# A change to a kernel

A Trainium2 kernel in raw Bass. Each change is traced through the code before it is run; then its result is given, and at the end why.

## The inputs

From the reference program:

~~~python
D_MODEL = 1024
BATCH = 1
SEQ = 512
DEPTH = 1
PLE_DIM = 256
A_HEADS = 8
A_HEAD_DIM = 64
A_WIDTH = A_HEADS * A_HEAD_DIM
DILATED_PATTERNS = ((128, 1), (512, 4), (2048, 16))
ATT_BLOCK = 128
B_HEADS = 4
B_HEAD_DIM = 128
B_WIDTH = B_HEADS * B_HEAD_DIM
CONV_WIDTH = 4
DELTA_CHUNK = 64
MIX_WIDTH = A_WIDTH + B_WIDTH
IN_SIZES = (A_WIDTH, A_WIDTH, A_WIDTH, B_WIDTH, B_WIDTH, B_WIDTH, B_WIDTH, B_HEADS, B_HEADS)
IN_COLS = sum(IN_SIZES)
N_EXPERTS = 32
TOP_K = 4
D_EXPERT = D_MODEL
SWIGLU_LIMIT = 7.0
SWIGLU_ALPHA = 1.702
MOE_BLOCK = 128
LN_EPS = 1e-5
RMS_EPS = 1e-6
L2_EPS = 1e-6
DEEPNORM_ALPHA = (2.0 * DEPTH) ** 0.25
DEEPNORM_BETA = (8.0 * DEPTH) ** -0.25
kernel_name = "hymba_dilated_deltanet_moe_deepnorm"
~~~

The reference program's inputs, by name, type and shape:

~~~text
x: float32 [1, 512, 1024]
p: float32 [1, 1, 512, 256]
w_in: float32 [1, 1024, 3592]
conv_w: float32 [1, 4, 1536]
a_log: float32 [1, 4]
dt_bias: float32 [1, 4]
gnorm_w: float32 [1, 128]
w_out: float32 [1, 1024, 1024]
ln1_g: float32 [1, 1024]
ln1_b: float32 [1, 1024]
w_router: float32 [1, 1024, 32]
b_router: float32 [1, 32]
w_gate_up: float32 [1, 32, 1024, 2048]
b_gate_up: float32 [1, 32, 2048]
w_down: float32 [1, 32, 1024, 1024]
b_down: float32 [1, 32, 1024]
w_ple_gate: float32 [1, 1024, 1024]
b_ple_gate: float32 [1, 1024]
w_ple_proj: float32 [1, 256, 1024]
ln2_g: float32 [1, 1024]
ln2_b: float32 [1, 1024]
~~~

## The kernel

This version passes the check below. Parts that the changes do not touch are left out, as marked.

~~~python
import math
from contextlib import ExitStack
import numpy as np
import concourse.bass as bass
from concourse import mybir
F32 = mybir.dt.float32
F32R = mybir.dt.float32r
BF16 = mybir.dt.bfloat16
I32 = mybir.dt.int32
U32 = mybir.dt.uint32
ALU = mybir.AluOpType
ACT = mybir.ActivationFunctionType
AX = mybir.AxisListType
P = 128
SEQ = 512
D = 1024
NT = SEQ // P
KD = D // P
HA, EA = 8, 64
HB = 4
# ... lines 21 to 23 left out
FE = 1024
KF = FE // P
TW = 2 * FE
# ... lines 27 to 30 left out
LEVELS = 7
NBLK = 7
SLOTS = 3
BLK = KD * 512
CAP = SEQ
SKIP = 1 << 20
C_IDENT, C_ONES, C_UPPER, C_NEGM, C_STRICT = 0, 128, 256, 384, 512
C_STRIP = 640
C_LEVEL = C_STRIP + SEQ
C_ESEL = C_LEVEL + LEVELS * P
C_EBASE = C_ESEL + NE
C_TOTAL = C_EBASE + NE
def constants():
# ... lines 44 to 51 left out
    count = np.zeros((P, SEQ))
    for window, dil in ((128, 1), (512, 4), (2048, 16)):
        count += (dist >= 0) & (dist % dil == 0) & (dist <= window // dil * dil)
    c[:, C_STRIP:C_STRIP + SEQ] = np.where(count > 0, np.log(np.maximum(count, 1)), NEG)
    for lv in range(LEVELS):
# ... lines 57 to 63 stand in the diff
def table_rows():
    t = np.zeros((P, NE * CAP // P * 4), np.int32)
    t[:, 0::4] = SKIP
    t[:, 1::4] = SKIP
    return t
# ... lines 69 to 75 left out
def hybrid_layer(nc, x, xT, pT, w_in, conv_w, a_log, dt_bias, gnorm_w, w_out, ln1_g, ln1_b,
                 w_router, b_router, w_gate_up, b_gate_up, w_down, b_down,
                 w_ple_gate, b_ple_gate, w_ple_proj, ln2_g, ln2_b, consts, table0, pay0, out):
    ctx = ExitStack()
    with ctx:
        def sb(name, shape, dt=F32):
            return ctx.enter_context(nc.sbuf_tensor(name, shape, dt))
        def sem(name):
            return ctx.enter_context(nc.semaphore(name))
# ... lines 85 to 89 left out
        with nc.sbuf_tensor("W", [P, 3 * FE * KD], F32) as W:
            pass
        WR = sb("WR", [P, 3 * FE * KD], F32R)
        def w_in_view(ring, s):
            return ring[:, s * BLK:(s + 1) * BLK].rearrange("p (k n) -> p k n", k=KD)
        w_in_raw = [w_in_view(W, s) for s in range(SLOTS)]
# ... lines 96 to 98 left out
        gu_tile = [W[:, k * 2 * FE:(k + 1) * 2 * FE] for k in range(KD)]
        dn_tile = [W[:, (2 * KD + k) * FE:(2 * KD + k + 1) * FE] for k in range(KF)]
        LT = W[:, 0:2048].rearrange("p (h n) -> p h n", h=HB)
        KB = W[:, 2048:4096].rearrange("p (h n) -> p h n", h=HB)
        KDEC = W[:, 4096:6144].rearrange("p (h n) -> p h n", h=HB)
        VB = W[:, 6144:8192].rearrange("p (h n) -> p h n", h=HB)
        AT = W[:, 8192:10240].rearrange("p (h n) -> p h n", h=HB)
# ... lines 106 to 112 stand in the diff
        ZT = sb("ZT", [P, NT, SEQ])
        S2 = sb("S2", [P, 3, SEQ])
        with ExitStack() as front:
            def sf(name, shape):
                return front.enter_context(nc.sbuf_tensor(name, shape, F32))
            with nc.sbuf_tensor("XA", [P, KD, SEQ], F32) as XA:
# ... lines 119 to 121 left out
            PT = sf("PT", [P, 4, SEQ])
            DT = sf("DT", [P, 12, SEQ])
            VT = sf("VT", [P, NT, SEQ])
        w_hi = sb("w_hi", [P, 2, TW], F32R)
        w_lo = sb("w_lo", [P, 2, TW], F32R)
# ... lines 127 to 133 left out
        X1T = DT[:, 4:12, :]
# ... lines 135 to 138 left out
        def y_in(t, k):
            tile = ((6, 7), (9, 10), (5, 8), (11, 6))[t][k // 2]
            return W[:, tile * TW + (k % 2) * D:tile * TW + (k % 2 + 1) * D]
        C = sb("C", [P, C_TOTAL])
        ident = C[:, C_IDENT:C_IDENT + P]
        ones = C[:, C_ONES:C_ONES + P]
        upper = C[:, C_UPPER:C_UPPER + P]
        negm = C[:, C_NEGM:C_NEGM + P]
        strict = C[:, C_STRICT:C_STRICT + P]
        w_ba = sb("w_ba", [P, KD, 2 * HB])
        w_ba_hi, w_ba_lo = (sb(n, [P, KD, 2 * HB], F32R) for n in ("w_ba_hi", "w_ba_lo"))
        cw = sb("cw", [P, 12, 4])
        na = sb("na", [P, HB])
        dtb = sb("dtb", [P, HB])
        nw = sb("nw", [P, P])
        w_rt = sb("w_rt", [P, KD, NE])
# ... lines 155 to 161 stand in the diff
        BAT = S2[0:2 * HB, 2, :]
        BETA, GG, GC, GL, EGC, EGL, EKD, BKE, XX, E1, SP1 = cols[2:13]
        nmax, den, rden = (small[:, 208 + 32 * j:240 + 32 * j] for j in range(3))
        MS, RSD = cols[19], cols[20]
        stat = small[:, 336:336 + 12]
# ... lines 167 to 192 left out
        bias_t = C[0:3, C_STRIP:C_STRIP + FE].bitcast(BF16)
        ones3 = sb("ones3", [3, P], BF16)
        PS = ctx.enter_context(nc.psum_tensor("PS", [P, 8, 512], F32))
        PROJ_BANK = (4, 6)
        SUM_BANK = (2, 3, 4, 5, 0, 1, 6, 7)
        bank = [PS[:, b, :] for b in range(8)]
        ld_c, ld_xa, ld_xb, ld_small, ld_bgu = (sem(n) for n in ("ld_c", "ld_xa", "ld_xb", "ld_small", "ld_bgu"))
# ... lines 200 to 207 stand in the diff
        ld_bias, ld_xslot, st_out = (sem(n) for n in ("ld_bias", "ld_xslot", "st_out"))
        ld_y = [[sem(f"ld_y{t}_{pair}") for pair in range(2)] for t in range(NT)]
        (split_done, x_hi, x_lo, wi_hi, wi_lo, proj_done, evac_done, conv_done, ba_split, ba_mm, ba_rows, ba_done, silu_done,
# ... lines 211 to 217 stand in the diff
         ple_gmm, ple_mm, ple_sig, ple_read, rows_ready, tab_done,
         dch, ach) = (sem(n) for n in (
            "split_done x_hi x_lo wi_hi wi_lo proj_done evac_done conv_done ba_split ba_mm ba_rows ba_done silu_done "
# ... lines 221 to 227 stand in the diff
            "ple_gmm ple_mm ple_sig ple_read rows_ready tab_done dch ach").split())
        (xg_zero, gathered, xgt_mm, xh_ready, xl_ready, hi_ready, lo_ready, hi_used, w_used, h_read, g_ready, sig_ready, m_ready,
         act_ready, at_mm, ah_ready, al_ready, y_evac, y_sent, dg_ready, gi_ready,
         fin_pair, fin_rstd, fin_scaled, fin_done, fin_last, pool_steps) = (sem(n) for n in (
            "xg_zero gathered xgt_mm xh_ready xl_ready hi_ready lo_ready hi_used w_used h_read g_ready sig_ready m_ready "
# ... lines 233 to 237 left out
        w_pg_k = w_ple_gate[0].rearrange("(k p) n -> p k n", p=P)
        w_pj_k = w_ple_proj[0].rearrange("(k p) n -> p k n", p=P)
        gu_d = w_gate_up[0].rearrange("e (k p) n -> e k p n", p=P)
        dn_d = w_down[0].rearrange("e (q j p) n -> e q p j n", p=P, j=2)
        dn_raw = [W[:, (KD + q) * TW:(KD + q + 1) * TW] for q in range(KF // 2)]
        dn_pair = [t.rearrange("p (j n) -> p j n", j=2) for t in dn_raw]
# ... lines 244 to 260 left out
        def _(sp):
# ... lines 262 to 265 left out
            sp.dma_start(C[:, :], consts).then_inc(ld_c, 16)
# ... lines 267 to 283 left out
            for j in range(SLOTS, NBLK):
                sp.wait_ge(proj_done, 4 * (j - SLOTS + 1))
                sp.dma_start(w_in_raw[j % SLOTS], w_in_k[:, :, j * 512:(j + 1) * 512]).then_inc(ld_w[j % SLOTS], 16)
            sp.wait_ge(proj_done, 28)
            sp.wait_ge(nrm_mm, 8)
            sp.dma_start(W[:, 16384:24576].rearrange("p (k n) -> p k n", k=KD), w_out_k).then_inc(ld_wout, 16)
            sp.wait_ge(o_mm, HA)
            sp.dma_start(PJ[0], w_pj_k[:, :, 0:512]).then_inc(ld_ple, 16)
            sp.wait_ge(dp_la, HB)
            sp.wait_ge(dp_qdec, HB)
            sp.dma_start(X1, x.rearrange("(t p) n -> p t n", p=P)).then_inc(ld_x, 16)
            sp.wait_ge(dp_lt, 2 * HB)
# ... lines 296 to 326 stand in the diff
                for k in range(KD):
                    sp.wait_ge(lo_ready, before + k + 1)
                    sp.dma_start(gu_tile[k], gu_d[e, k]).then_inc(ld_gu[k], 16)
                    if k == 2:
                        sp.wait_ge(w_used, before + 1)
                        sp.dma_start(bias_t, bias_parts[e]).then_inc(ld_bias, 16)
            def load_down(e, before):
                for q in range(KF // 2):
                    sp.wait_ge(lo_ready, before + q + 1)
                    sp.dma_start(dn_pair[q], dn_d[e, q]).then_inc(ld_dn[q], 16)
# ... lines 337 to 339 left out
            with sp.Fori(2, NE - 1) as i:
# ... lines 341 to 345 left out
            with sp.If(n_extra > 0):
                with sp.Fori(0, n_extra) as j:
# ... lines 348 to 350 left out
                    sp.dma_start(xslot[:, :], table[bass.ds(row, P), :]).then_inc(ld_xslot, 16)
# ... lines 352 to 354 left out
            sp.dma_start(X1C, x1_cols).then_inc(ld_ple, 16)
            sp.dma_start(PG[1], w_pg_k[:, :, 512:1024]).then_inc(ld_ple, 16)
            sp.dma_start(LN2[:, 0, :], ln2_g.partition_broadcast(P)).then_inc(ld_ln2, 16)
            sp.dma_start(LN2[:, 1, :], ln2_b.partition_broadcast(P)).then_inc(ld_ln2, 16)
# ... lines 359 to 373 left out
        def _(pe):
            mm, tr = nc.tensor.matmul, nc.tensor.transpose
            def project(g):
# ... lines 377 to 379 left out
                for half in range(2):
                    if g == 0:
                        pe.wait_ge(x_lo, half + 1)
                    if j == 0:
                        pe.wait_ge(wi_lo, 2 * blk + half + 1)
# ... lines 385 to 392 left out
                last.then_inc(proj_done, 1)
# ... lines 394 to 432 left out
            for m in range(16):
                if m == 3:
                    pe.wait_ge(gates_f, 1)
                    mm(bank[7][:, 0:16], upper, GG, start=True, stop=True)
                    mm(bank[7][:, 16:32], ones, GG, start=True, stop=True).then_inc(gc_mm, 1)
# ... lines 438 to 447 left out
            for n in range(8):
# ... lines 449 to 452 left out
                mm(bank[SUM_BANK[n]], ones, SQ[:, n, :], start=True, stop=True).then_inc(nrm_mm, 1)
# ... lines 454 to 465 left out
            def grams(h):
                a = 4 * (h % 2)
                pe.wait_ge(dp_kb, h + 1)
                if h >= 2:
                    pe.wait_ge(dp_lt, 2 * (h - 1))
                for t in range(NT):
                    s = slice(t * P, (t + 1) * P)
                    mm(bank[a + 2][:, s], DT[:, 4 + h, s], QK[:, h, s], start=True, stop=True)
                    last = mm(bank[a + 3][:, s], DT[:, 4 + h, s], DT[:, h, s], start=True, stop=True)
# ... lines 475 to 477 left out
                for t in range(NT):
                    s = slice(t * P, (t + 1) * P)
                    tr(bank[a][:, s], DT[:, 4 + h, s], ident)
                    last = tr(bank[a + 1][:, s], DT[:, 8 + h, s], ident)
                last.then_inc(dp_tr, 1)
            spread(0)
            spread(1)
            for h in range(HB):
# ... lines 486 to 497 stand in the diff
                                  DD[:, h, c, 0, :], start=True, stop=True)
                    last.then_inc(inv_a, 1)
                def correct(h):
                    pe.wait_ge(inv_t1, lv * HB + h + 1)
                    pe.wait_ge(dd_ready, lv * HB + h + 3)
                    for c in range(NT):
                        b = bank[3 * (h % 2) + 1 + c // 2]
                        o = (c % 2) * 2 * P
                        mm(b[:, o:o + P], DD[:, h, c, 1, :], T1[:, h, c * P:(c + 1) * P], start=True, stop=True)
                        last = mm(b[:, o + P:o + 2 * P], T1[:, h, c * P:(c + 1) * P], DD[:, h, c, 1, :],
                                  start=True, stop=True)
                    last.then_inc(inv_b, 1)
                times_l(0)
                times_l(1)
                correct(0)
                times_l(2)
                correct(1)
# ... lines 515 to 522 stand in the diff
                    last = mm(bank[6 + h % 2][:, c * P:(c + 1) * P], KB[:, h, c * P:(c + 1) * P], DD[:, h, c, 1, :],
                              start=True, stop=True)
                last.then_inc(w_mm, 1)
            pe.wait_ge(w_evac, HB)
            pe.wait_ge(st_zero, 1)
            pe.wait_ge(dp_qdec, HB)
            def scan(c):
# ... lines 530 to 533 left out
                for h in range(HB):
                    hs = slice(h * P, (h + 1) * P)
                    mm(bank[0][:, hs], DD[:, h, c, 1, :], VB[:, h, s], start=True, stop=False)
# ... lines 537 to 543 left out
                if c >= 2:
                    pe.wait_ge(y_norm, c - 1)
# ... lines 546 to 557 left out
            def mix(c):
                s = slice(c * P, (c + 1) * P)
                if c == 0:
                    pe.wait_ge(ld_wout, 16)
# ... lines 562 to 564 left out
                for half in range(2):
                    for k in range(KD):
                        y = MXA[:, k, s] if k < 4 else MXB[:, k - 4, s]
                        last = mm(bank[5 + half], y, dn_tile[k][:, half * 512:(half + 1) * 512],
                                  start=(k == 0), stop=(k == KD - 1))
                last.then_inc(mix_mm, 1)
            def x1_transpose(t):
                pe.wait_ge(x1_ready, t + 1)
                for q in range(2):
                    if t or q:
                        pe.wait_ge(xt_evac, 2 * t + q)
                    for j in range(4):
# ... lines 577 to 582 stand in the diff
            scan(2)
            mix(0)
            y_transpose(1)
            scan(3)
            mix(1)
            x1_transpose(0)
            y_transpose(2)
            mix(2)
            x1_transpose(1)
# ... lines 592 to 597 stand in the diff
                last = mm(bank[0][0:NE, :], w_rt[:, k, :], X1T[:, k, :], start=(k == 0), stop=(k == KD - 1))
            last.then_inc(rt_t, 1)
            pe.wait_ge(rt_biased, 1)
# ... lines 601 to 621 stand in the diff
                    for q in range(2):
                        mm(bank[6 + q], gT[:, s], b_dn[:, q * 512:(q + 1) * 512], start=True, stop=True)
                elif n >= 2:
                    pe.wait_ge(ple_read, n - 1)
# ... lines 626 to 632 stand in the diff
                    mm(bank[1][:, t * NE:(t + 1) * NE], ones, memb[:, s, :], start=(s == 0), stop=False)
                mm(bank[1][:, t * NE:(t + 1) * NE], strict, memb[:, t, :], start=(t == 0), stop=True)
            for s in range(NT):
                last = mm(bank[1][:, 4 * NE:5 * NE], ones, memb[:, s, :], start=(s == 0), stop=(s == NT - 1))
            last.then_inc(pos_mm, 1)
            pe.wait_ge(gm_ready, 1)
            for t in range(NT):
                last = tr(bank[0][0:NE, t * P:(t + 1) * P], gmat[:, t, :], ident)
            last.then_inc(gT_mm, 1)
            def transpose_rows(i, src, done, first_bank=6):
                for q in range(2):
                    for j in range(4):
                        k = 4 * q + j
                        last = tr(bank[first_bank + q][:, j * P:(j + 1) * P], src[:, k * P:(k + 1) * P], ident)
# ... lines 647 to 704 left out
            pe.wait_ge(ple_sig, NT)
# ... lines 706 to 737 left out
        def _(act):
            A = nc.scalar.activation
            chain = [0]
            def link(ins):
                chain[0] += 1
                ins.then_inc(ach, 1)
                act.wait_ge(ach, chain[0])
            def w_in_upper(blk):
                for half in range(2):
                    ks = slice(4 * half, 4 * half + 4)
                    if blk == 0:
                        act.wait_ge((ld_xa, ld_xb)[half], 32)
                        A(XTH[:, ks, :], XA[:, ks, :], ACT.Copy).then_inc(x_hi, 1)
                    else:
                        act.wait_ge(ld_w[blk % SLOTS], w_in_loads(blk))
                    if blk >= 2:
                        act.wait_ge(proj_done, 4 * (blk - 1))
                    A(w_in_hi[blk % 2][:, ks, :], w_in_raw[blk % SLOTS][:, ks, :], ACT.Copy).then_inc(wi_hi, 1)
# ... lines 756 to 759 left out
            A(w_ba_hi[:, :, :], w_ba[:, :, :], ACT.Copy).then_inc(ba_split, 1)
            link(A(na[:, :], na[:, :], ACT.Exp))
            link(nc.scalar.mul(na[:, :], na[:, :], -1.0))
            for g in range(12):
                if g in (4, 8):
                    w_in_upper(g // 4 + 1)
                act.wait_ge(proj_done, g + 1)
                blk, j = divmod(g, 4)
                dst = (QK[:, j, :], QK[:, 4 + j, :], VT[:, j, :])[blk]
                A(dst, bank[g % 2], ACT.Copy).then_inc(evac_done, 1)
# ... lines 770 to 774 left out
            def evac_probs(n):
# ... lines 776 to 779 left out
                A(PT[:, 0:i + 1, i * P:(i + 1) * P],
                  bank[4 + n % 2][:, 0:(i + 1) * P].rearrange("p (k n) -> p k n", n=P), ACT.Copy).then_inc(tr_evac, 1)
            def evac_out(h):
                r0 = (h % 2) * EA
                act.wait_ge(o_mm, h + 1)
                A(MXA[r0:r0 + EA, h // 2, :], bank[6][r0:r0 + EA, :], ACT.Copy).then_inc(o_evac, 1)
            def silu(t, n):
                A(t, t, ACT.Silu).then_inc(silu_done, 1)
            for m in range(16):
# ... lines 789 to 811 left out
                if m >= 13:
                    g = 12 + m - 1
                    act.wait_ge(proj_done, g + 1)
                    A(ZT[:, g - 24, :], bank[g % 2], ACT.Copy).then_inc(evac_done, 1)
# ... lines 816 to 818 left out
            act.wait_ge(proj_done, 28)
            A(ZT[:, 3, :], bank[27 % 2], ACT.Copy).then_inc(evac_done, 1)
# ... lines 821 to 827 left out
            def spread_exp(h):
# ... lines 829 to 832 left out
                A(PT[:, h, :], PT[:, h, :], ACT.Exp).then_inc(dp_dec, 1)
            def evac_v(h):
                a = 4 * (h % 2)
                act.wait_ge(dp_tr, h + 1)
                for t in range(NT):
                    s = slice(t * P, (t + 1) * P)
                    j = t * HB + h
                    last = A(VB[:, h, s], bank[a + 1][:, s], ACT.Copy, scale=BETA[:, j:j + 1])
                last.then_inc(dp_kbvb, 1)
            act.wait_ge(gsc_done, 1)
            spread_exp(0)
            spread_exp(1)
            for h in range(HB):
# ... lines 846 to 851 stand in the diff
                act.wait_ge(w_mm, h + 1)
                A(T1[:, h, :], bank[6 + h % 2], ACT.Copy, scale=-1.0).then_inc(w_evac, 1)
            def scan_evac(c):
                act.wait_ge(scan_v, c + 1)
                A(VN, bank[0], ACT.Copy).then_inc(scan_vn, 1)
# ... lines 857 to 866 left out
            def y_evac_t(c):
                act.wait_ge(yt_mm, c + 1)
                A(MXB[:, :, c * P:(c + 1) * P], bank[4].rearrange("p (h n) -> p h n", n=P),
                  ACT.Copy).then_inc(mix_ready, 1)
# ... lines 871 to 873 left out
            def x1_evac(t):
                for q in range(2):
                    act.wait_ge(xt_mm, 2 * t + q + 1)
                    A(X1T[:, 4 * q:4 * q + 4, t * P:(t + 1) * P], bank[7].rearrange("p (k n) -> p k n", n=P),
                      ACT.Copy).then_inc(xt_evac, 1)
# ... lines 879 to 901 left out
            A(gT, bank[0][0:NE, :], ACT.Copy).then_inc(gT_evac, 1)
            def ple_sigmoid(n):
                act.wait_ge(ple_gmm, n + 1)
                if n >= 2:
                    act.wait_ge(ple_read, n - 1)
                A(s_ple[n // NT][:, n % 2, :], bank[2 + n % 2], ACT.Sigmoid).then_inc(ple_sig, 1)
            for t in range(NT):
                ple_sigmoid(t)
                if t == NT - 1:
                    act.wait_ge(xgt_mm, 1)
                    A(xh[:, :, :], PS[:, 0:2, :].rearrange("p b n -> p (b n)").rearrange("p (k n) -> p k n", k=KD),
                      ACT.Copy).then_inc(xh_ready, 1)
                if t == 1:
                    act.wait_ge(ld_gu[0], 16)
                    A(w_hi[:, 0, :], gu_tile[0], ACT.Copy).then_inc(hi_ready, 1)
            six_seven = PS[:, 6:8, :].rearrange("p b n -> p (b n)").rearrange("p (k n) -> p k n", k=KD)
            def rows_out(i):
                act.wait_ge(xgt_mm, i + 1)
                A(xh[:, :, :], six_seven, ACT.Copy).then_inc(xh_ready, 1)
# ... lines 921 to 923 left out
            def acts_out(i):
                act.wait_ge(at_mm, i + 1)
                A(ah[:, :, :], six_seven, ACT.Copy).then_inc(ah_ready, 1)
            def y_out(i, at):
                act.wait_ge(w_used, at + KF // 2)
# ... lines 929 to 931 left out
            def hi_parts(i, raws, loads, at, first, last):
                for k in range(first, last):
# ... lines 934 to 937 left out
                    A(w_hi[:, k % 2, :], raws[k], ACT.Copy).then_inc(hi_ready, 1)
# ... lines 939 to 944 left out
            A(junk[:, 0:1], one_c[:, :], ACT.Copy).then_inc(y_evac, 1)
# ... lines 946 to 981 left out
            for t in range(NT):
                ple_sigmoid(NT + t)
                deviation(t, norm=1)
                if t < NT - 1:
                    act.wait_ge(fin_rstd, t + 1)
                    A(X1[:, t, :], X1[:, t, :], ACT.Copy, scale=rstd[:, t:t + 1]).then_inc(fin_scaled, 1)
        @block.vector
        def _(dve):
            V = nc.vector
            chain = [0]
            def link(ins):
                chain[0] += 1
                ins.then_inc(dch, 1)
                dve.wait_ge(dch, chain[0])
# ... lines 996 to 1000 left out
            def w_in_lower(blk):
                for half in range(2):
                    ks = slice(4 * half, 4 * half + 4)
                    if blk == 0:
                        dve.wait_ge(x_hi, half + 1)
                        V.tensor_tensor(XTL[:, ks, :], XA[:, ks, :], XTH[:, ks, :].bitcast(F32),
                                        ALU.subtract).then_inc(x_lo, 1)
                    dve.wait_ge(wi_hi, 2 * blk + half + 1)
                    V.tensor_tensor(w_in_lo[blk % SLOTS][:, ks, :], w_in_raw[blk % SLOTS][:, ks, :],
                                    w_in_hi[blk % 2][:, ks, :].bitcast(F32), ALU.subtract).then_inc(wi_lo, 1)
# ... lines 1011 to 1013 left out
            V.tensor_tensor(w_ba_lo[:, :, :], w_ba[:, :, :], w_ba_hi[:, :, :].bitcast(F32),
                            ALU.subtract).then_inc(ba_split, 1)
# ... lines 1016 to 1036 left out
            V.scalar_tensor_tensor(SP1, XX, -1.0, XX, ALU.mult, ALU.max).then_inc(route_e, 1)
            def score(n):
# ... lines 1039 to 1044 left out
                V.scalar_tensor_tensor(s, bank[2 + n % 2][:, 0:w], EA ** -0.5,
                                       C[:, C_STRIP + P * (NT - 1 - i):C_STRIP + SEQ],
                                       ALU.mult, ALU.add).then_inc(sc_read, 1)
                dve.wait_ge(sc_read, n + 1)
                V.tensor_reduce(nmax[:, n:n + 1], s, AX.X, ALU.max, negate=True).then_inc(sc_max, 1)
            def normalise(n):
# ... lines 1051 to 1054 left out
                V.tensor_scalar(s, s, rden[:, n:n + 1], None, ALU.mult).then_inc(p_norm, 1)
            def conv(c):
                g = 12 + c
                dve.wait_ge(proj_done, g + 1)
# ... lines 1059 to 1067 left out
            for m in range(16):
                if m in (1, 4, 8):
                    w_in_lower({1: 4, 4: 5, 8: 6}[m])
                if m == 2:
# ... lines 1072 to 1075 left out
                    V.tensor_tensor(GG.rearrange("p (t h) -> p t h", h=HB), SP1.rearrange("p (t h) -> p t h", h=HB),
                                    na[:, :].unsqueeze(1).to_broadcast([P, NT, HB]), ALU.mult).then_inc(gates_f, 1)
                if m == 4:
# ... lines 1079 to 1081 left out
                    V.tensor_tensor(EKD, GL, GC, ALU.subtract).then_inc(route_e, 1)
                if m == 6:
                    dve.wait_ge(route_exp, 5)
                    V.tensor_tensor(BKE, BETA, EGC, ALU.mult).then_inc(gsc_done, 1)
# ... lines 1086 to 1093 left out
            for n in range(8):
                dve.wait_ge(nrm_rs, 1 + (n >= 4) + (n >= 6))
                d = DT[:, n, :]
                V.scalar_tensor_tensor(d, d, P ** -0.5 if n < HB else 1.0, bank[SUM_BANK[n]],
                                       ALU.mult, ALU.mult).then_inc(nrm_done, 1)
            dve.wait_ge(nrm_done, 8)
            def decays(h):
# ... lines 1101 to 1107 left out
                V.tensor_tensor(QK[:, h, :], DT[:, 4 + h, :], bank[a + 1], ALU.mult).then_inc(dp_kb, 1)
            def grams(h):
# ... lines 1110 to 1112 left out
                V.tensor_tensor(LT[:, h, :], bank[a + 2], S2[:, h % 2, :], ALU.mult).then_inc(dp_lt, 1)
                V.tensor_tensor(AT[:, h, :], bank[a + 3], PT[:, h, :], ALU.mult).then_inc(dp_lt, 1)
                dve.wait_ge(dp_tr, h + 1)
                for t in range(NT):
                    s = slice(t * P, (t + 1) * P)
                    last = V.tensor_scalar(KDEC[:, h, s], bank[a][:, s], EKD[:, t * HB + h:t * HB + h + 1], None,
                                           ALU.mult)
                    last = V.tensor_scalar(KB[:, h, s], bank[a][:, s], BKE[:, t * HB + h:t * HB + h + 1], None,
                                           ALU.mult)
                last.then_inc(dp_kdec, 1)
# ... lines 1123 to 1154 stand in the diff
                    hs = slice(h * P, (h + 1) * P)
                    V.scalar_tensor_tensor(ST[(c + 1) % 2][:, hs], ST[c % 2][:, hs],
                                           EGL[:, c * HB + h:c * HB + h + 1], bank[1][:, hs],
                                           ALU.mult, ALU.add).then_inc(scan_st, 1)
                dve.wait_ge(scan_st, HB * (c + 1))
            def y_scale(c):
# ... lines 1161 to 1164 left out
                for h in range(HB):
                    hs = slice(h * P, (h + 1) * P)
                    last = V.scalar_tensor_tensor(YT[:, hs], bank[2 + c % 2][:, hs],
                                                  RSD[:, c * HB + h:c * HB + h + 1], nw[:, :], ALU.mult, ALU.mult)
                last.then_inc(y_norm, 1)
# ... lines 1170 to 1176 left out
            def divide_shift(t, b, done, norm=0):
# ... lines 1178 to 1180 left out
                V.scalar_tensor_tensor(row, row, rstd[:, t:t + 1], b, ALU.mult, ALU.add).then_inc(done, 1)
            def residual(c):
                dve.wait_ge(mix_mm, c + 1)
                if c == 0:
                    dve.wait_ge(ld_x, 16)
                V.scalar_tensor_tensor(X1[:, c, :], X1[:, c, :], ALPHA, PS[:, 5:7, :].rearrange("p b n -> p (b n)"),
                                       ALU.mult, ALU.add).then_inc(mix_read, 1)
                dve.wait_ge(mix_read, c + 1)
                if c == 0:
                    dve.wait_ge(ld_ln, 32)
# ... lines 1191 to 1212 left out
            V.tensor_tensor(gate[:, :, :], topv[:, :, 0:TOPK], topv[:, :, 0:1].to_broadcast([P, NT, TOPK]),
                            ALU.subtract).then_inc(route_e, 1)
# ... lines 1215 to 1264 left out
            def ple_product(n):
                dve.wait_ge(ple_sig, n + 1)
# ... lines 1267 to 1269 left out
            for t in range(NT):
                if t == NT - 1:
                    dve.wait_ge(xh_ready, 1)
                    V.tensor_tensor(xl[:, :, :], PS[:, 0:2, :].rearrange("p b n -> p (b n)").rearrange("p (k n) -> p k n", k=KD),
                                    xh[:, :, :].bitcast(F32), ALU.subtract).then_inc(xl_ready, 1)
# ... lines 1275 to 1280 left out
                if t == 1:
                    dve.wait_ge(hi_ready, 1)
                    V.tensor_tensor(w_lo[:, 0, :], gu_tile[0], w_hi[:, 0, :].bitcast(F32),
                                    ALU.subtract).then_inc(lo_ready, 1)
            six_seven = PS[:, 6:8, :].rearrange("p b n -> p (b n)").rearrange("p (k n) -> p k n", k=KD)
            def lo_parts(raws, at, first, last):
                for k in range(first, last):
# ... lines 1288 to 1290 left out
                    V.tensor_tensor(w_lo[:, k % 2, :], raws[k], w_hi[:, k % 2, :].bitcast(F32),
                                    ALU.subtract).then_inc(lo_ready, 1)
            def clamp(i, at):
# ... lines 1294 to 1301 left out
                V.tensor_tensor(s_t, g_t, s_t, ALU.mult).then_inc(m_ready, 1)
            def swiglu(i):
                dve.wait_ge(h_read, i + 1)
                dve.wait_ge(m_ready, i + 1)
                V.scalar_tensor_tensor(g_t, u_t, 1.0, s_t, ALU.add, ALU.mult).then_inc(act_ready, 1)
            def rows_rest(i):
                dve.wait_ge(xh_ready, i + 1)
                V.tensor_tensor(xl[:, :, :], six_seven, xh[:, :, :].bitcast(F32), ALU.subtract).then_inc(xl_ready, 1)
            def acts_rest(i):
                dve.wait_ge(ah_ready, i + 1)
                V.tensor_tensor(al[:, :, :], six_seven, ah[:, :, :].bitcast(F32), ALU.subtract).then_inc(al_ready, 1)
# ... lines 1313 to 1349 left out
            for t in range(NT):
# ... lines 1351 to 1359 left out
                if t == 0:
                    dve.wait_ge(ld_ln2, 32)
# ... lines 1362 to 1368 left out
        def _(pool):
            G = nc.gpsimd
            pool.wait_ge(proj_done, 24)
            pool.wait_ge(silu_done, 2)
            for n in range(8):
                G.tensor_tensor(SQ[:, n, :], DT[:, n, :], DT[:, n, :], ALU.mult).then_inc(sq_done, 1)
# ... lines 1375 to 1383 stand in the diff
                    pool.wait_ge(dp_lt, 2 * (h - 1))
                G.tensor_tensor(S2[:, h % 2, :].rearrange("p (c n) -> p c n", n=P),
                                PT[:, h, :].rearrange("p (c n) -> p c n", n=P),
                                strict.unsqueeze(1).to_broadcast([P, NT, P]), ALU.mult).then_inc(dp_decs, 1)
            def decay_q(h):
                pool.wait_ge(dp_la, h + 1)
                pool.wait_ge(dp_e, h + 1)
                G.tensor_tensor(DT[:, h, :], DT[:, h, :], QK[:, 4 + h, :], ALU.mult).then_inc(dp_qdec, 1)
# ... lines 1392 to 1399 left out
            def gate_y(c):
                pool.wait_ge(y_norm, c + 1)
                G.tensor_tensor(YT, YT, ZT[:, c, :], ALU.mult).then_inc(y_gated, 1)
# ... lines 1403 to 1406 left out
            G.memset(xg, 0.0).then_inc(xg_zero, 1)
# ... lines 1408 to 1417 left out
            def gather(i, tokens):
                G.tensor_copy(g_idx[:, :], tokens).then_inc(gi_ready, 1)
# ... lines 1420 to 1424 left out
            def take_slots(what):
                G.tensor_copy(d_idx[:, :], what).then_inc(dg_ready, 1)
# ... lines 1427 to 1458 left out
            def pair(t):
                pool.wait_ge(ld_y[t][0], 32)
                G.tensor_tensor(y_in(t, 0), y_in(t, 0), y_in(t, 1), ALU.add).then_inc(fin_pair, 1)
            def shift(t):
                pool.wait_ge(fin_scaled, t + 1)
                G.tensor_tensor(X1[:, t, :], X1[:, t, :], LN2[:, 1, :], ALU.add).then_inc(fin_done, 1)
            pool.wait_ge(ld_ln2, 32)
# ... lines 1466 to 1500 left out
~~~

## The check

Each version is built for the chip and then run in the instruction-level simulator with its race detector on. The run must end, and the outputs must be finite and agree with the reference within bounds. A version can fail by a data race, a semaphore race, a deadlock, NaN or inf, wrong values, a read of memory that it has not written, or a refusal by the build. The simulator fills memory that was never written with NaN and refuses most reads of bytes that still belong to an earlier tile. The race detector takes semaphore waits and drains, with what follows from them, as order. Queue order serves between TensorE's matmuls and transposes, except in the row-tile case below; on another engine it does not order a compute instruction's write after an earlier compute instruction's read, whatever the distance. It also counts as data races, when nothing orders them, two engines on one PSUM bank and 32-partition quadrant, reads included; two matmuls from different row tiles of one tiling mode into one bank and quadrant; and two Pool instructions in which different Q7 cores both read or both write the same 16 partitions, the cores being counted from each operand's start partition. A wait on an engine's compute instruction covers its earlier compute instructions. Most reads of SBUF or PSUM bytes last written under another tensor's name are refused, padding included.

## Change 1, to the kernel above

~~~diff
--- before.py
+++ after.py
@@ -57,7 +57,8 @@
         m = 1 << lv
         same = (r[:, None] // (2 * m)) == (r[None, :] // (2 * m))
         off = ((r[:, None] // m) % 2 == 1) & ((r[None, :] // m) % 2 == 0)
-        c[:, C_LEVEL + lv * P:C_LEVEL + (lv + 1) * P] = same & off
+        mask = same & off
+        c[:, C_LEVEL + lv * P:C_LEVEL + (lv + 1) * P] = mask if lv else mask.T
     c[:, C_ESEL:C_ESEL + NE] = np.arange(NE)
     c[:, C_EBASE:C_EBASE + NE] = np.arange(NE) * CAP
     return c
@@ -106,7 +107,7 @@
         T1 = W[:, 10240:12288].rearrange("p (h n) -> p h n", h=HB)
         SQ = W[:, (SLOTS + 1) * BLK:(SLOTS + 2) * BLK].rearrange("p (n c) -> p n c", n=8)
         DD = W[:, 12288:16384].rearrange("p (h c s n) -> p h c s n", h=HB, c=NT, s=2)
-        PG = [W[:, o:o + BLK].rearrange("p (k n) -> p k n", k=KD) for o in (8 * TW, 2 * TW)]
+        PG = [W[:, o:o + BLK].rearrange("p (k n) -> p k n", k=KD) for o in (6 * TW, 2 * TW)]
         X1C = W[:, 0:BLK].rearrange("p (k n) -> p k n", k=KD)
         QK = sb("QK", [P, KD, SEQ])
         X1 = QK[:, :, :].rearrange("p k n -> p (k n)").rearrange("p (t n) -> p t n", t=NT)
@@ -155,7 +156,7 @@
         b_rt = sb("b_rt", [NE, 1])
         logitT = DT[0:NE, 1, :]
         b_dn = XA[0:NE, 6:8, :].rearrange("p a n -> p (a n)")
-        b_pg = (PT[0:1, 0, :], S2[0:1, 2, :])
+        b_pg = (VT[0:1, 2, :], S2[0:1, 2, :])
         small = sb("small", [P, 512])
         cols = [small[:, j * 16:(j + 1) * 16] for j in range(32)]
         BA = small[:, 0:32]
@@ -200,8 +201,9 @@
         ld_w = [sem(f"ld_w{j}") for j in range(SLOTS)]
         def w_in_loads(blk):
             return 16 * (blk // SLOTS + (1 if blk % SLOTS else 0))
-        ld_wout, ld_x, ld_ln, ld_ple, ld_ln2 = (sem(n) for n in ("ld_wout", "ld_x", "ld_ln", "ld_ple", "ld_ln2"))
-        PLE_LOADS = (16 * 5, 16 * 9)
+        ld_wout, ld_x, ld_ln, ld_ple, ld_bdn, ld_ln2 = (
+            sem(n) for n in ("ld_wout", "ld_x", "ld_ln", "ld_ple", "ld_bdn", "ld_ln2"))
+        PLE_LOADS = (16 * 4, 16 * 8)
         st_bias, st_table, st_x1, ld_slots = (sem(n) for n in ("st_bias", "st_table", "st_x1", "ld_slots"))
         ld_gu = [sem(f"ld_gu{k}") for k in range(KD)]
         ld_dn = [sem(f"ld_dn{q}") for q in range(KF // 2)]
@@ -211,7 +213,7 @@
          sc_mm, sc_read, sc_exp, sc_max, p_norm, tr_mm, tr_evac, o_mm, o_evac,
          sq_done, nrm_mm, nrm_ln, nrm_rs, nrm_done, gates_f, gc_mm, gsc_done,
          dp_bc, dp_arg, dp_kb, dp_e, dp_dec, dp_decs, dp_la, dp_lt, dp_tr, dp_kdec, dp_kbvb, dp_qdec,
-         dd_ready, inv_a, inv_t1, inv_b, w_mm, w_evac,
+         dt_ready, dt_mm, dd_ready, inv_a, inv_t1, inv_b, w_mm, w_evac,
          st_zero, scan_v, scan_vn, scan_s, scan_st, scan_o, sq_sum, rms_done, y_norm, y_gated, yt_mm, mix_ready,
          mix_mm, mix_read, ln_mv, ln_std, x1_ready, xt_mm, xt_evac,
          rt_t, rt_biased, rt_mm, rt_memb, pos_mm, route_exp, route_e, gm_ready, gT_mm, gT_evac, extra_ready,
@@ -221,7 +223,7 @@
             "sc_mm sc_read sc_exp sc_max p_norm tr_mm tr_evac o_mm o_evac "
             "sq_done nrm_mm nrm_ln nrm_rs nrm_done gates_f gc_mm gsc_done "
             "dp_bc dp_arg dp_kb dp_e dp_dec dp_decs dp_la dp_lt dp_tr dp_kdec dp_kbvb dp_qdec "
-            "dd_ready inv_a inv_t1 inv_b w_mm w_evac "
+            "dt_ready dt_mm dd_ready inv_a inv_t1 inv_b w_mm w_evac "
             "st_zero scan_v scan_vn scan_s scan_st scan_o sq_sum rms_done y_norm y_gated yt_mm mix_ready "
             "mix_mm mix_read ln_mv ln_std x1_ready xt_mm xt_evac "
             "rt_t rt_biased rt_mm rt_memb pos_mm route_exp route_e gm_ready gT_mm gT_evac extra_ready "
@@ -296,31 +298,31 @@
             sp.dma_start(LN[:, 0, :], ln1_g.partition_broadcast(P)).then_inc(ld_ln, 16)
             sp.dma_start(LN[:, 1, :], ln1_b.partition_broadcast(P)).then_inc(ld_ln, 16)
             sp.dma_start(S2[:, 0:2, :], pT).then_inc(ld_ple, 16)
+            sp.dma_start(b_pg[0], b_ple_gate[:, 0:512]).then_inc(ld_ple, 16)
             sp.wait_ge(scan_o, NT)
-            for k in range(KD):
+            sp.dma_start(PG[0], w_pg_k[:, :, 0:512]).then_inc(ld_ple, 16)
+            for k in range(6):
                 sp.dma_start(gu_tile[k], gu_d[0, k]).then_inc(ld_gu[k], 16)
             sp.wait_ge(st_bias, 48)
             sp.dma_start(bias_t, bias_parts[0]).then_inc(ld_bias, 16)
             sp.wait_ge(x1_ready, 1)
             sp.dma_start(x1_rows[0:P, :], X1[:, 0, :]).then_inc(st_x1, 16)
             sp.wait_ge(mix_mm, NT)
-            sp.dma_start(PG[0], w_pg_k[:, :, 0:512]).then_inc(ld_ple, 16)
-            for q in (2, 3):
+            for q in range(KF // 2):
                 sp.dma_start(dn_pair[q], dn_d[0, q]).then_inc(ld_dn[q], 16)
             sp.wait_ge(scan_vn, NT)
             sp.wait_ge(yt_mm, NT)
-            sp.dma_start(b_dn, b_down[0]).then_inc(ld_ple, 16)
+            sp.dma_start(b_dn, b_down[0]).then_inc(ld_bdn, 16)
             for t in range(1, NT):
                 sp.wait_ge(x1_ready, t + 1)
                 sp.dma_start(x1_rows[t * P:(t + 1) * P, :], X1[:, t, :]).then_inc(st_x1, 16)
-            sp.dma_start(b_pg[0], b_ple_gate[:, 0:512]).then_inc(ld_ple, 16)
             sp.wait_ge(xt_evac, 2 * NT)
             sp.dma_start(x1_cols, X1T).then_inc(st_x1, 16)
             sp.wait_ge(tab_done, 16 * NT * TOPK)
             sp.dma_start(slots[:, :, :], table.rearrange("(e c) w -> c e w", c=CAP)[0:P]).then_inc(ld_slots, 16)
             sp.wait_ge(ple_mm, NT)
-            for q in range(2):
-                sp.dma_start(dn_pair[q], dn_d[0, q]).then_inc(ld_dn[q], 16)
+            for k in (6, 7):
+                sp.dma_start(gu_tile[k], gu_d[0, k]).then_inc(ld_gu[k], 16)
             sp.dma_start(PJ[1], w_pj_k[:, :, 512:1024]).then_inc(ld_ple, 16)
             sp.dma_start(b_pg[1], b_ple_gate[:, 512:1024]).then_inc(ld_ple, 16)
             def load_gate_up(e, before):
@@ -486,12 +488,18 @@
                 grams(h)
                 if h + 2 < HB:
                     spread(h + 2)
-            pe.wait_ge(dd_ready, HB)
             pe.wait_ge(dp_kdec, HB)
             pe.wait_ge(dp_kbvb, HB)
             pe.wait_ge(dp_lt, 2 * HB)
-            with pe.Fori(0, LEVELS) as lv:
-                def times_l(h):
+            for h in range(HB):
+                pe.wait_ge(dt_ready, h + 1)
+                if h >= 2:
+                    pe.wait_ge(dd_ready, h - 1)
+                for c in range(NT):
+                    last = tr(bank[6 + h % 2][:, c * P:(c + 1) * P], DD[:, h, c, 1, :], ident)
+                last.then_inc(dt_mm, 1)
+            with pe.Fori(0, LEVELS - 2) as lv:
+                def times_l(h, lv=lv):
                     pe.wait_ge(dd_ready, lv * HB + h + 1)
                     for c in range(NT):
                         last = mm(bank[3 * (h % 2)][:, c * P:(c + 1) * P], LT[:, h, c * P:(c + 1) * P],
@@ -515,8 +523,23 @@
                 times_l(3)
                 correct(2)
                 correct(3)
+            def correct_last(h):
+                pe.wait_ge(inv_t1, (LEVELS - 2) * HB + h + 1)
+                pe.wait_ge(dd_ready, (LEVELS - 2) * HB + h + 3)
+                for c in range(NT):
+                    last = mm(bank[3 * (h % 2) + 1][:, c * P:(c + 1) * P], T1[:, h, c * P:(c + 1) * P],
+                              DD[:, h, c, 1, :], start=True, stop=True)
+                last.then_inc(inv_b, 1)
+            times_l(0, LEVELS - 2)
+            times_l(1, LEVELS - 2)
+            correct_last(0)
+            times_l(2, LEVELS - 2)
+            correct_last(1)
+            times_l(3, LEVELS - 2)
+            correct_last(2)
+            correct_last(3)
             for h in range(HB):
-                pe.wait_ge(dd_ready, LEVELS * HB + h + 1)
+                pe.wait_ge(dd_ready, (LEVELS - 1) * HB + h + 1)
                 if h >= 2:
                     pe.wait_ge(w_evac, h - 1)
                 for c in range(NT):
@@ -577,6 +600,19 @@
                         k = 4 * q + j
                         last = tr(bank[7][:, j * P:(j + 1) * P], X1[:, t, k * P:(k + 1) * P], ident)
                     last.then_inc(xt_mm, 1)
+            def ple_gate(n):
+                half, t = divmod(n, NT)
+                if t == 0:
+                    pe.wait_ge(ld_ple, PLE_LOADS[half])
+                if n == 0:
+                    pe.wait_ge(y_norm, NT)
+                    pe.wait_ge(xt_evac, 2)
+                if n >= 2:
+                    pe.wait_ge(ple_sig, n - 1)
+                for k in range(KD):
+                    mm(bank[2 + n % 2], (X1T, X1C)[half][:, k, t * P:(t + 1) * P], PG[half][:, k, :],
+                       start=(k == 0), stop=False)
+                mm(bank[2 + n % 2], ones[0:1, :], b_pg[half], start=False, stop=True).then_inc(ple_gmm, 1)
             scan(0)
             scan(1)
             y_transpose(0)
@@ -592,6 +628,7 @@
             y_transpose(3)
             mix(3)
             x1_transpose(2)
+            ple_gate(0)
             x1_transpose(3)
             pe.wait_ge(xt_evac, 2 * NT)
             for k in range(KD):
@@ -601,21 +638,12 @@
             for t in range(NT):
                 last = tr(bank[1][:, t * NE:(t + 1) * NE], logitT[:, t * P:(t + 1) * P], ident[0:NE, 0:NE])
             last.then_inc(rt_mm, 1)
-            def ple_gate(n):
-                half, t = divmod(n, NT)
-                if t == 0:
-                    pe.wait_ge(ld_ple, PLE_LOADS[half])
-                if n >= 2:
-                    pe.wait_ge(ple_sig, n - 1)
-                for k in range(KD):
-                    mm(bank[2 + n % 2], (X1T, X1C)[half][:, k, t * P:(t + 1) * P], PG[half][:, k, :],
-                       start=(k == 0), stop=False)
-                mm(bank[2 + n % 2], ones[0:1, :], b_pg[half], start=False, stop=True).then_inc(ple_gmm, 1)
             def ple_rest(n):
                 half, t = divmod(n, NT)
                 s = slice(t * P, (t + 1) * P)
                 if n == 0:
                     pe.wait_ge(gT_evac, 1)
+                    pe.wait_ge(ld_bdn, 16)
                 if half == 0:
                     if n:
                         pe.wait_ge(ple_read, n)
@@ -626,7 +654,6 @@
                 b = bank[PROJ_BANK[half] + n % 2]
                 mm(b, S2[:, 0, s], PJ[half][:, 0, :], start=True, stop=False)
                 mm(b, S2[:, 1, s], PJ[half][:, 1, :], start=False, stop=True).then_inc(ple_mm, 1)
-            ple_gate(0)
             pe.wait_ge(rt_memb, 1)
             for t in range(NT):
                 for s in range(t):
@@ -846,6 +873,9 @@
                 evac_v(h)
                 if h + 2 < HB:
                     spread_exp(h + 2)
+            for h in range(HB):
+                act.wait_ge(dt_mm, h + 1)
+                A(DD[:, h, :, 0, :], bank[6 + h % 2].rearrange("p (c n) -> p c n", n=P), ACT.Copy).then_inc(dd_ready, 1)
             act.wait_ge(evac_done, 16)
             silu(ZT[:, :, :], 4)
             for h in range(HB):
@@ -1123,32 +1153,55 @@
             dve.wait_ge(gsc_done, 1)
             decays(0)
             decays(1)
+            def pairs_inverse(h):
+                t1 = T1[:, h, :].rearrange("p (c n) -> p c n", n=P)
+                pairs = C[:, C_LEVEL:C_LEVEL + P].unsqueeze(1).to_broadcast([P, NT, P])
+                if h == 0:
+                    dve.wait_ge(proj_done, 28)
+                dve.wait_ge(dp_lt, 2 * h + 1)
+                link(V.tensor_tensor(t1, LT[:, h, :].rearrange("p (c n) -> p c n", n=P), pairs, ALU.mult))
+                V.tensor_tensor(DD[:, h, :, 1, :], ident.unsqueeze(1).to_broadcast([P, NT, P]), t1,
+                                ALU.subtract).then_inc(dt_ready, 1)
             for h in range(HB):
                 grams(h)
                 if h + 2 < HB:
                     decays(h + 2)
-            dve.wait_ge(dd_ready, HB)
-            with dve.Fori(0, LEVELS) as lv:
-                level = C[:, bass.ds(lv * P + C_LEVEL, P)].unsqueeze(1).to_broadcast([P, NT, P])
-                def mask_t1(h):
-                    dve.wait_ge(inv_a, lv * HB + h + 1)
-                    V.tensor_tensor(T1[:, h, :].rearrange("p (c n) -> p c n", n=P),
-                                    bank[3 * (h % 2)].rearrange("p (c n) -> p c n", n=P), level,
-                                    ALU.mult).then_inc(inv_t1, 1)
+                pairs_inverse(h)
+            def mask_t1(h, lv, level):
+                dve.wait_ge(inv_a, lv * HB + h + 1)
+                V.tensor_tensor(T1[:, h, :].rearrange("p (c n) -> p c n", n=P),
+                                bank[3 * (h % 2)].rearrange("p (c n) -> p c n", n=P), level,
+                                ALU.mult).then_inc(inv_t1, 1)
+            with dve.Fori(0, LEVELS - 2) as lv:
+                level = C[:, bass.ds(lv * P + C_LEVEL + P, P)].unsqueeze(1).to_broadcast([P, NT, P])
                 def update(h):
                     dve.wait_ge(inv_b, lv * HB + h + 1)
                     b = 3 * (h % 2) + 1
                     d = DD[:, h, :, :, :].rearrange("p c s n -> p (c s n)")
                     V.tensor_tensor(d, d, PS[:, b:b + 2, :].rearrange("p b n -> p (b n)"),
                                     ALU.subtract).then_inc(dd_ready, 1)
-                mask_t1(0)
-                mask_t1(1)
+                mask_t1(0, lv, level)
+                mask_t1(1, lv, level)
                 update(0)
-                mask_t1(2)
+                mask_t1(2, lv, level)
                 update(1)
-                mask_t1(3)
+                mask_t1(3, lv, level)
                 update(2)
                 update(3)
+            def update_last(h):
+                dve.wait_ge(inv_b, (LEVELS - 2) * HB + h + 1)
+                d = DD[:, h, :, 1, :]
+                V.tensor_tensor(d, d, bank[3 * (h % 2) + 1].rearrange("p (c n) -> p c n", n=P),
+                                ALU.subtract).then_inc(dd_ready, 1)
+            level = C[:, C_LEVEL + (LEVELS - 1) * P:C_LEVEL + LEVELS * P].unsqueeze(1).to_broadcast([P, NT, P])
+            mask_t1(0, LEVELS - 2, level)
+            mask_t1(1, LEVELS - 2, level)
+            update_last(0)
+            mask_t1(2, LEVELS - 2, level)
+            update_last(1)
+            mask_t1(3, LEVELS - 2, level)
+            update_last(2)
+            update_last(3)
             def state(c):
                 dve.wait_ge(scan_s, c + 1)
                 for h in range(HB):
@@ -1375,9 +1428,6 @@
             pool.wait_ge(proj_done, 28)
             G.memset(ST[0], 0.0).then_inc(st_zero, 1)
             pool.wait_ge(ld_c, 16)
-            for h in range(HB):
-                G.tensor_copy(DD[:, h, :, :, :].rearrange("p c s n -> p (c s) n"),
-                              ident.unsqueeze(1).to_broadcast([P, 2 * NT, P])).then_inc(dd_ready, 1)
             def strict_decay(h):
                 pool.wait_ge(dp_dec, h + 1)
                 if h >= 2:
~~~

### Trace

1. The diff, hunk by hunk.
 - `constants`: level 0's mask is transposed.
 - `PG[0]` moves from W[16384:20480] to W[12288:16384], which is `DD`.
 - `b_pg[0]` moves from PT row 0 to `VT[0:1, 2, :]`.
 - New semaphores are `ld_bdn`, `dt_ready` and `dt_mm`. `PLE_LOADS` becomes (64, 128).
 - SP: the bias row and `PG[0]` load earlier, gu tiles 6 and 7 later, and dn pairs 0 and 1 earlier.
 - PE: transposes into banks 6/7 are added, the level loop has 5 trips, `correct_last` is added, and `ple_gate(0)` moves up.
 - ACT copies banks 6/7 into `DD[:, h, :, 0, :]` and increments `dd_ready`.
 - DVE gains `pairs_inverse` and `update_last`, and loses `dve.wait_ge(dd_ready, HB)`.
 - Pool loses the identity copies that gave the first four `dd_ready`.

2. Is the algebra right? `grams` forms K^T·KB, so `LT` holds L^T. `times_l` gives L·DD0, and `correct` makes DD1^T·T1 and T1^T·DD1, which `update` subtracts from slot 0 and slot 1. Hence DD0 is D and DD1 is D^T. Level 0 starting from identity gives D^T = I − mask.T∘L^T, which is `ident` minus `LT` times the transposed mask. The PE transpose then gives D for slot 0. The values agree.

3. Level indices. Trips lv=0..4 use `lv * P + C_LEVEL + P`, which are levels 1 to 5. The tail uses `C_LEVEL + (LEVELS - 1) * P`, level 6. `correct_last` makes only T1^T·D^T, and the later readers printed use slot 1 (`DD[:, h, c, 1, :]`). Increments of `dd_ready` are 4 + 5·4 + 4 = 28; the final waits are 25..28.

4. `pairs_inverse` on DVE. `T1` and `DD` lie in W; `dve.wait_ge(proj_done, 28)` precedes their first writes. `LT` is read after `dve.wait_ge(dp_lt, 2 * h + 1)`. The subtract reads T1 after `link` waits on `dch`. A later `mask_t1` overwrites T1, but it waits on `inv_a`, which follows `dt_ready`, `dt_mm` and `dd_ready` for that head. With these waits, these VectorE operands in SBUF break no rule.

5. Banks 6/7 for the transposes. `grams(3)` wrote them with a=4, and DVE read them before `dp_lt` 8, which PE awaits. Heads 2 and 3 reuse a bank after `pe.wait_ge(dd_ready, h - 1)`, values 1 and 2. At that point only ACT can have incremented, because the first DVE `update` needs `inv_b`. These two waits are sound.

6. Now the level loop's first trip, with lv=0. ACT's four increments are a1..a4; DVE's `update(0)` gives d1. PE has issued all transposes but has awaited only a2.
 - `times_l(0)` waits `dd_ready` ≥ 1 and `times_l(1)` waits ≥ 2.
 - `correct(0)` waits `inv_t1` ≥ 1 and `dd_ready` ≥ 0+0+3 = 3, then increments `inv_b` to 1.
 - `update(0)` on DVE waits `inv_b` ≥ 1 and does d1.
 - `times_l(2)` waits ≥ 3.
 - `correct(1)` waits ≥ 0+1+3 = 4.
 - `times_l(3)` waits ≥ 4.

7. Can d1 arrive before a4? The chain behind d1 is `inv_b` 1, then `correct(0)`, then `dd_ready` 3, which is a1..a3. a4 comes from ACT's copy for h=3, which waits only on `dt_mm` 4. No printed DVE instruction between here and `update(0)` waits on that copy: `mask_t1(0)` and `mask_t1(1)` wait on `inv_a` 1 and 2, which PE makes after `dd_ready` 1 and 2. So nothing orders a4 and d1.

8. What follows? The value 4 can be reached by a1..a4 or by a1..a3 plus d1. In the second case `times_l(3)` reads `DD[:, 3, c, 0, :]` before ACT has written it. The page on the big picture in the Trainium skill says engines run in parallel and synchronize only through semaphores, so ACT being early in practice is not an order. The removed lines are those that closed this: `pe.wait_ge(dd_ready, HB)` before the loop and `dve.wait_ge(dd_ready, HB)` in front of DVE's. Both are gone, and two engines now increment one semaphore.

9. Does a later wait repair it? `times_l(3)` has no wait besides `dd_ready` ≥ 4, and `correct(1)` adds only `inv_t1` ≥ 2. The ambiguity stands at `correct(1)` first, then at `times_l(3)`. On a likely timeline a4 comes well before d1, so values would probably be right; the check still asks for an order.

10. PSUM banks in the tail. `correct_last(h)` waits `dd_ready` ≥ 20+h+3, the update of h−2, for banks 1 and 4. `times_l(2, 5)` reuses bank 0 after `correct_last(0)` awaited `inv_t1` 21. These close.

11. SP's moved loads. `PG[0]` over DD is issued after `scan_o` ≥ 4, and the printed scan matmul reads DD ahead of that count; the rest of `scan` is left out. gu tiles 6 and 7 overwrite `PG[0]` after `ple_mm` ≥ 4. dn pairs 0 and 1 cover `w_out`, whose readers end at `mix_mm` 4. The bias copy onto C follows `scan_o`, after all level masks are read.

12. `ld_ple` counts PJ[0], pT, b_pg[0] and PG[0] = 64, then PJ[1], b_pg[1], X1C and PG[1] = 128. The second group begins after `ple_mm` 4, so the wait for 64 is unambiguous. `b_dn` has its own `ld_bdn`, awaited in `ple_rest(0)`. `VT` row 2 is written after SP's earlier `o_mm` wait; what else sits in `VT` is in left-out lines.

13. `ple_gate(0)` early: bank 2 is free by `y_norm` ≥ 4, X1T for tokens 0..127 by `xt_evac` ≥ 2, and its loads need only scans already issued. No cycle appears.

14. Weighing: the arithmetic, bank reuse and moved loads hold on the printed lines. The one fault is the `dd_ready` wait for 4, which ACT's fourth copy or DVE's first update can meet. It is a property of the semaphore order rather than of one schedule, so a semaphore-race report is expected, ahead of a data race on `DD[:, 3, :, 0, :]`.

Verdict before the run: it fails with a semaphore race (chance of passing: 16 in 100).

### Result

The version failed with a semaphore race.

~~~text
SemaphoreRace: DVE (I-4719) increments semaphore 185:dd_ready from 4 to 5 and is not ordered after PE (I-1700)'s wait for it >= 4, which can be met by Activation (I-3598) (incremented it to 4) and also by this update: on hardware the wait may pass after either.
~~~

## Trying a fix

Steps 6 to 8 found this fault: the message's ACT increment to 4 is a4, its DVE increment from 4 to 5 is d1 of `update(0)`. PE's wait for 4 can count either. The repair can order d1 after a4; DVE waiting for `HB` before its loop does so for every later update.

~~~diff
--- before.py
+++ after.py
@@ -1173,4 +1173,5 @@
                                 bank[3 * (h % 2)].rearrange("p (c n) -> p c n", n=P), level,
                                 ALU.mult).then_inc(inv_t1, 1)
+            dve.wait_ge(dd_ready, HB)
             with dve.Fori(0, LEVELS - 2) as lv:
                 level = C[:, bass.ds(lv * P + C_LEVEL + P, P)].unsqueeze(1).to_broadcast([P, NT, P])
~~~

Only ACT's four copies can bring `dd_ready` to 4 before DVE passes the new wait, so every DVE increment follows all increments that PE's waits for 1 to 4 count. No count changes. No cycle appears: the copies need `dt_mm`, which needs `dt_ready`, and DVE has issued all four of those before it waits. The remaining risk is a second fault behind this one, most likely in the moved loads, whose neighbours such as the other users of `VT` are left out. Chance of passing: 84 in 100.

The patched version passed the check.

The run confirms that `update(0)` behind all four of ACT's copies closes the race, and no second fault showed, so the doubt over the moved loads did not come true; the patched version was not run on a chip. The patch cures the fault but orders slightly more than it must: `mask_t1(0)` and `mask_t1(1)` now also await the fourth copy. The same wait inside `update`, ahead of its subtraction, would not hold them; it was not run.

## Why change 1 failed

Before the change, `pe.wait_ge(dd_ready, HB)` and `dve.wait_ge(dd_ready, HB)` held both engines until Pool's four identity copies were done.

A chip is exposed in principle: if DVE's update came first, `times_l(3)` could read head 3's slot 0 before ACT wrote it.

The trace in hindsight. The forecast was right. Steps 6 and 7 decided it, and they hold.

Step 10, "the update of h−2", is true only for heads 2 and 3. For heads 0 and 1 the waits are 23 and 24, which the last loop trip's updates of heads 2 and 3 meet. The bank reuse still closes.

Step 4's link through `dd_ready` fails for head 3 on trip 0, since `times_l(3)` may pass without ACT's fourth copy; `dt_ready` 4, which PE awaits earlier, still orders T1.

Step 8's "two engines now increment one semaphore" describes nothing new, since Pool and DVE shared `dd_ready` before.

Steps 11 and 12 rested partly on left-out parts of `scan` and on `VT`. The patched version keeps those loads, banks and the new algebra and passes, which settles these doubts for the check.

To carry over. When two engines increment one semaphore and a change removes a wait for the first engine's full count, test each later wait for every mix of the two engines' increments that can reach its value.
